# A change to a kernel

A Trainium2 kernel in raw Bass. Each change is traced through the code before it is run; then its result is given, and at the end why.

## The inputs

From the reference program:

~~~python
D_MODEL = 2048
BATCH = 1
SEQ = 256
DEPTH = 1
CHUNK = 64
N_META = 16
LEFT_PAD = CHUNK - N_META
Q_BLOCK = 128
MLA_HEADS = 16
Q_LORA = 512
KV_LORA = 512
QK_NOPE = 128
QK_ROPE = 64
V_HEAD = 128
MLA_WIDTH = MLA_HEADS * V_HEAD
MLA_SCALE = (QK_NOPE + QK_ROPE) ** -0.5
RET_HEADS = 8
RET_DK = 256
RET_DV = 256
RET_WIDTH = RET_HEADS * RET_DV
ROPE_BASE = 10000.0
IN_SIZES = (Q_LORA, KV_LORA, QK_ROPE, RET_HEADS * RET_DK, RET_HEADS * RET_DK, RET_WIDTH, RET_WIDTH, D_MODEL, D_MODEL)
IN_WIDTH = sum(IN_SIZES)
N_GROUPS = 4
EXPERTS_PER_GROUP = 8
N_EXPERTS = N_GROUPS * EXPERTS_PER_GROUP
TOP_K = 2
D_FF_EXPERT = 512
MOE_BLOCK = 128
ALPHA = (2.0 * DEPTH) ** 0.25
BETA = (8.0 * DEPTH) ** -0.25
LN_EPS = 1e-5
kernel_name = 'hybrid_mla_retention_hmoe_deepnorm'
_drawn_inputs = setup_inputs
def setup_inputs(seed: int = 0) -> dict:
    key = jax.random.key(seed)
    ks = jax.random.split(key, 24)
    f32 = jnp.float32
    def nrm(k, shape, scale):
        return jax.random.normal(k, shape, f32) * scale
    return {
        'x': nrm(ks[0], (BATCH, SEQ, D_MODEL), 1.0),
        'meta': nrm(ks[1], (N_META, D_MODEL), 1.0),
        'ln_in_g': 1.0 + nrm(ks[2], (D_MODEL,), 0.02),
        'ln_in_b': nrm(ks[3], (D_MODEL,), 0.02),
        'w_in': nrm(ks[4], (DEPTH, D_MODEL, IN_WIDTH), D_MODEL ** -0.5),
        'w_uq': nrm(ks[5], (DEPTH, Q_LORA, MLA_HEADS * (QK_NOPE + QK_ROPE)), Q_LORA ** -0.5),
        'w_ukv': nrm(ks[6], (DEPTH, KV_LORA, MLA_HEADS * (QK_NOPE + V_HEAD)), KV_LORA ** -0.5),
        'cq_g': 1.0 + nrm(ks[7], (DEPTH, Q_LORA), 0.02),
        'ckv_g': 1.0 + nrm(ks[8], (DEPTH, KV_LORA), 0.02),
        'ret_gn_g': 1.0 + nrm(ks[9], (DEPTH, RET_WIDTH), 0.02),
        'w_pa': nrm(ks[10], (DEPTH, MLA_WIDTH, D_MODEL), BETA * MLA_WIDTH ** -0.5),
        'w_pb': nrm(ks[11], (DEPTH, RET_WIDTH, D_MODEL), BETA * RET_WIDTH ** -0.5),
        'w_out': nrm(ks[12], (DEPTH, D_MODEL, D_MODEL), BETA * D_MODEL ** -0.5),
        'ln1_g': 1.0 + nrm(ks[13], (DEPTH, D_MODEL), 0.02),
        'ln1_b': nrm(ks[14], (DEPTH, D_MODEL), 0.02),
        'w_group': nrm(ks[15], (DEPTH, D_MODEL, N_GROUPS), D_MODEL ** -0.5),
        'b_group': nrm(ks[16], (DEPTH, N_GROUPS), 0.01),
        'w_expert': nrm(ks[17], (DEPTH, D_MODEL, N_EXPERTS), D_MODEL ** -0.5),
        'b_expert': nrm(ks[18], (DEPTH, N_EXPERTS), 0.01),
        'w1': nrm(ks[19], (DEPTH, N_EXPERTS, D_MODEL, D_FF_EXPERT), D_MODEL ** -0.5),
        'w3': nrm(ks[20], (DEPTH, N_EXPERTS, D_MODEL, D_FF_EXPERT), D_MODEL ** -0.5),
        'w2': nrm(ks[21], (DEPTH, N_EXPERTS, D_FF_EXPERT, D_MODEL), BETA * D_FF_EXPERT ** -0.5),
        'ln2_g': 1.0 + nrm(ks[22], (DEPTH, D_MODEL), 0.02),
        'ln2_b': nrm(ks[23], (DEPTH, D_MODEL), 0.02),
    }
def setup_inputs(seed=0):
    import zlib
    import numpy as np
    out = dict(_drawn_inputs(seed))
    spreads = {}
    factors = {'w_uq': 2.671,
     'cq_g': 8.0,
     'ckv_g': 8.0,
     'ret_gn_g': 32.166,
     'b_expert': 16.603,
     'ln2_g': 22.495,
     'ln2_b': 22.981,
     'b_group': 40.806}
    for name, (base, spread) in spreads.items():
        noise = np.random.default_rng([zlib.crc32(name.encode()), seed]).standard_normal(out[name].shape)
        drawn = base * np.exp(spread * noise) if base else spread * noise
        out[name] = __import__('jax').numpy.asarray(drawn.astype(out[name].dtype))
    for name, factor in factors.items():
        out[name] = (out[name] * factor).astype(out[name].dtype)
    return out
~~~

## The kernel

This version passes the check below. Parts that the changes do not touch are left out, as marked.

~~~python
from contextlib import ExitStack
import concourse.bass as bass
from concourse import mybir
F32 = mybir.dt.float32
F32R = mybir.dt.float32r
I32 = mybir.dt.int32
U32 = mybir.dt.uint32
ALU = mybir.AluOpType
ACT = mybir.ActivationFunctionType
AXX = mybir.AxisListType.X
P = 128
D_MODEL = 2048
KD = D_MODEL // P
N_META = 16
SEQ = 256
TT = SEQ // P
# ... lines 17 to 33 left out
N_EXP = N_GROUPS * PER_GROUP
FF = 512
KF = FF // P
SLOTS = 64
# ... lines 38 to 46 left out
N_KV = N_KR + 1
N_Q = N_KV + MLA_PAIRS
# ... lines 49 to 54 left out
def need(eng, sem, value):
    if not isinstance(value, int) or value > 0:
        eng.wait_ge(sem, value)
class Chain:
    def __init__(self, eng, sem):
        self.eng, self.sem, self.count, self.shift = eng, sem, 0, 0
    def after(self, ins):
        ins.then_inc(self.sem, 1)
        self.count += 1
        self.eng.wait_ge(self.sem, self.count + self.shift)
# ... lines 65 to 69 left out
def moe_trunk(nc, ins, out):
# ... lines 71 to 73 left out
    def place(name, shape, at, dtype=F32):
        size = 4
        for s in shape[1:]:
            size *= s
        assert base + at + size <= end, (name, base + at + size, end)
        return nc.alloc_sbuf_tensor_at(name, shape, dtype, offset=base + at)
    def sem(name):
        return ctx.enter_context(nc.semaphore(name))
    with ctx:
# ... lines 83 to 91 left out
        mrg = place("mrg", [P, TT, D_MODEL], 165888)
# ... lines 93 to 135 left out
        K0 = 204800
        ident = place("ident", [P, P], K0)
# ... lines 138 to 163 left out
        ps = ctx.enter_context(nc.psum_tensor("ps", [P, 8, 512], F32))
# ... lines 165 to 235 left out
        def rows(w, u, c0, width=512):
            return w[512 * u:512 * (u + 1), bass.ds(c0, width)].rearrange("(k p) n -> p k n", p=P)
# ... lines 238 to 246 left out
        PAIRS = N_EXP // 2
        SCRATCH_ROWS = 2 * SEQ
        OUTSIDE = 4 * SCRATCH_ROWS
        RING_AT = (32768, 49152, 0, 16384, 114688, 163840)
# ... lines 251 to 253 left out
        xs = place("xs", [P, TT, KD, P], 98304)
# ... lines 255 to 260 left out
        wr = place("wr", [P, KD, N_GROUPS + N_EXP], 199680)
        g1t = place("g1t", [P, KD], 201984)
        b1t = place("b1t", [P, KD], 202048)
        lgt = place("lgt", [N_GROUPS + N_EXP, SEQ], 199680)
        gwr = place("gwr", [P, KD, N_GROUPS + N_EXP], 202112)
        wsum = place("wsum", [P, 2, N_GROUPS + N_EXP], 204416)
        wsumb = place("wsumb", [P, 2, N_GROUPS + N_EXP], K0 + 3968)
        lraw = place("lraw", [P, TT, N_GROUPS + N_EXP], K0 + 4256)
        negmu = place("negmu", [P, TT], K0 + 4576)
# ... lines 270 to 276 stand in the diff
        ab = place("ab", [P, 2, FF], M0)
        sg = place("sg", [P, 4 * SLOTS], M0 + 4096)
        hv = place("hv", [P, KF, SLOTS], M0 + 5120)
        zeros = place("zeros", [P, 4 * SLOTS], 182272)
        pg = place("pg", [P, TT, 2 * SLOTS], M0 + 5120 + 1024)
# ... lines 282 to 299 left out
        before = place("before", [P, P], K0 + 3072)
        fold = place("fold", [P, SLOTS], K0 + 3584)
        order = place("order", [P, N_EXP], K0 + 3840)
        brt = place("brt", [P, N_GROUPS + N_EXP], K0 + 7616)
        nxf = place("nxf", [1, 4], K0 + 5664)
        nxi = place("nxi", [1, 4], K0 + 5696, I32)
# ... lines 306 to 313 stand in the diff
        s_h1 = sem("s_h1")
        s_ws = sem("s_ws")
        s_wsp = sem("s_wsp")
        s_wsc = sem("s_wsc")
        s_co = sem("s_co")
# ... lines 319 to 324 stand in the diff
        s_r1 = sem("s_r1")
        s_r2 = sem("s_r2")
        s_asg = sem("s_asg")
# ... lines 328 to 338 left out
        s_hm = sem("s_hm")
# ... lines 340 to 342 left out
        s_hp = sem("s_hp")
        s_hxh = sem("s_hxh")
        s_hxl = sem("s_hxl")
        s_pg = sem("s_pg")
        s_gt = sem("s_gt")
        s_xg = sem("s_xg")
        s_xgl = sem("s_xgl")
# ... lines 350 to 357 left out
        s_stc = sem("s_stc")
        s_own = sem("s_own")
# ... lines 360 to 372 left out
        w1, w3, w2 = ins["w1"][0], ins["w3"][0], ins["w2"][0]
# ... lines 374 to 389 left out
        def done(eng, turn, x):
            eng.wait_ge(s_used2, 24 * turn + x + 1)
        def body(first):
            return [*range(4), *range(4, 20)] if first else [*range(-4, 20)]
        def step(x, first):
            return x if first and x < 4 else x + 4
# ... lines 396 to 402 stand in the diff
        def sync_experts(sp):
            def load(turn, x, to, src):
                n = unit_no(turn, x)
                if n is None or n >= RING2:
                    done(sp, turn, x + LOAD2 - 1 - RING2)
                elif n < 4:
                    sp.wait_ge(s_ob, 2 * RET_PAIRS + 1)
                elif n < 8:
                    sp.wait_ge(s_wused, N_UNITS)
# ... lines 412 to 434 stand in the diff
                else:
                    down(turn, 12, 2 * p)
                    up(turn, 16, w3, 2 * p + 1)
            def one_round(turn, rounds):
                pair(turn, 0, first=True)
                with sp.Fori(1, PAIRS - 1) as p:
                    pair(turn + p, p)
                pair(turn + PAIRS - 1, PAIRS - 1, last=True)
                down(turn + PAIRS - 1, 20, N_EXP - 1)
                sp.wait_ge(s_all, rounds)
                for t in range(TT):
                    for r in range(2):
                        if isinstance(turn, int):
# ... lines 448 to 455 stand in the diff
            with sp.If(more > 0):
                with sp.Fori(0, more) as r:
                    sp.wait_ge(s_yy, TT * (r + 1))
                    one_round(PAIRS * (r + 1), r + 2)
            sp.dma_start(ln2g[:, :], ins["ln2_g"].broadcast_to([P, D_MODEL])).then_inc(s_ln2, 16)
            sp.dma_start(ln2b[:, :], ins["ln2_b"].broadcast_to([P, D_MODEL])).then_inc(s_ln2b, 16)
# ... lines 462 to 467 left out
        def stage_constants(pool):
# ... lines 469 to 481 left out
            nc.gpsimd.iota(tokm[:, :], [[P, TT]], -OUTSIDE, 1,
                           allow_small_or_imprecise_dtypes=True).then_inc(s_tok, 1)
        def pool_experts(pool):
            def scatter(filled, par):
                pool.wait_ge(s_h1, TT)
                pool.wait_ge(s_ye[par], filled)
# ... lines 488 to 498 stand in the diff
                if not isinstance(rounds, int):
                    pool.wait_ge(s_used2, 24 * PAIRS * rounds - 4)
                nc.gpsimd.tensor_tensor(marks[:, 5:6], half[:, 0:1], half[:, 0:1], ALU.mult).then_inc(s_all, 1)
            pairs(1, PAIRS)
# ... lines 503 to 509 left out
        def scalar_experts(act):
            def hi(turn, x):
# ... lines 512 to 514 left out
                if isinstance(turn, int) and 24 * turn + x <= HELD:
                    act.wait_ge(s_wused, N_UNITS)
                else:
# ... lines 518 to 524 stand in the diff
            def copy_up(turn, x, j, v):
                done(act, turn, x)
                need(act, s_hm, j)
                nc.scalar.activation(ab[:, v, :].rearrange("q (c p) -> q c p", c=KF),
                                     ps[:, v, :].rearrange("q (p c) -> q c p", c=KF),
                                     ACT.Copy).then_inc((s_ac, s_bc)[v], 1)
            def sigmoid(j):
                act.wait_ge(s_hm, j + 1)
                nc.scalar.activation(sg[:, :], ps[:, 6, 0:4 * SLOTS], ACT.Sigmoid).then_inc(s_sg, 1)
            def outputs(turn, x, j, par, before_):
# ... lines 535 to 537 left out
                nc.scalar.activation(yall[r, :].rearrange("p (b c) -> p b c", b=4), ps[r, 2:6, :],
                                     ACT.Copy, scale=wsc[r, par:par + 1]).then_inc(s_yc, 1)
            def last_outputs(turn):
                for c in range(2):
# ... lines 542 to 547 left out
                    nc.scalar.activation(yall[r, h].rearrange("p (b c) -> p b c", b=2), ps[r, b:b + 2, :],
                                         ACT.Copy, scale=wsc[r, 1:2]).then_inc((s_yh, s_yc)[c], 1)
            def pair(turn, par, first=False, early=None, last=False, rounds=None):
                for x in body(first):
# ... lines 552 to 572 left out
                    if k == (23 if last else 19):
                        outputs(turn, x, 2 * turn, 0, turn)
                    if k == 20 and last:
                        sigmoid(2 * turn + 1)
# ... lines 577 to 585 stand in the diff
            def one_round(turn, rounds, early=None):
                if not early:
                    for q in range(GQ):
# ... lines 589 to 593 left out
                with act.Fori(1, PAIRS // 2 - 1) as i:
# ... lines 595 to 605 left out
            for t in range(TT):
                act.wait_ge(s_h1, t + 1)
                nc.scalar.activation(xs[:, t, :, :], mrg[:, t, :].rearrange("q (p k) -> q k p", k=KD),
                                     ACT.Copy).then_inc(s_xs, 1)
# ... lines 610 to 625 left out
        def vector_experts(dve, own):
# ... lines 627 to 638 left out
            def stream(t):
                nc.vector.scalar_tensor_tensor(mrg[:, t, :], mrg[:, t, :], rstd[:, t:t + 1], ln1b[:, :], ALU.mult,
                                               ALU.add).then_inc(s_h1, 1)
            def gathered_rest(g, par, q, bank=None):
                dve.wait_ge(s_xg, GQ * g + q + 1)
                k = slice(4 * q, 4 * q + 4)
                nc.vector.tensor_tensor(xg[:, par, k, :, SLOTS:2 * SLOTS],
                                        ps[:, bank or 7 - q % 2, :].rearrange("p (k a s) -> p k a s", k=4, a=2),
                                        xg[:, par, k, :, 0:SLOTS].bitcast(F32), ALU.subtract).then_inc(s_xgl, 1)
# ... lines 648 to 684 left out
            own.after(nc.vector.scalar_tensor_tensor(r1[:, :, :], oh1[:, :, :], -4e30, r1[:, :, :], ALU.mult, ALU.add))
            first_max(r1[:, :, :], E, oh2[:, :, :], r2[:, :, :], rs[:, 8:10])
            routed.extend(range(begun + 1, own.count))
            nc.vector.tensor_tensor(asg[:, :, :], oh1[:, :, :], oh2[:, :, :], ALU.add).then_inc(s_asg, 1)
            dve.wait_ge(s_asg, 1)
            own.after(nc.vector.tensor_scalar(r1[:, :, :], asg[:, :, :], -1000.0, 1000.0, ALU.mult, ALU.add))
            dve.wait_ge(s_rank, 1)
            pr = ps[:, 6:8, 0:E]
# ... lines 693 to 704 stand in the diff
            nc.vector.tensor_reduce(rs[:, 18:19], r2[:, :, :].rearrange("p t e -> p (t e)"), AXX, ALU.max).then_inc(s_mxr, 1)
            lo(0, 2)
            for q in range(2, GQ):
# ... lines 708 to 719 left out
            def combine_weights():
# ... lines 721 to 732 left out
                own.after(nc.vector.tensor_tensor(rs[:, 16:18], ex[:, :, 0], ex[:, :, 1], ALU.add))
# ... lines 734 to 737 left out
                own.after(nc.vector.tensor_tensor(r2[:, :, :], oh2[:, :, :], ex[:, :, 1:2].broadcast_to([P, TT, E]), ALU.mult))
                own.after(nc.vector.tensor_tensor(wd[:, :, :, 0], wt[:, :, :], r2[:, :, :], ALU.add))
                dve.wait_ge(s_tok, 1)
# ... lines 741 to 747 stand in the diff
                ranks = rk_[:, :, bass.ds(2 * p, 2)].unsqueeze(3).broadcast_to([P, TT, 2, 2 * SLOTS])
                nc.vector.tensor_tensor(pd[:, :, :, :], slots, ranks, ALU.is_equal)
                nc.vector.tensor_copy(wdc[:, :, :, :], wd[:, :, bass.ds(2 * p, 2), :]).then_inc(s_pd, 1)
# ... lines 751 to 753 left out
            def product(j, par, before_):
# ... lines 755 to 763 left out
                nc.vector.tensor_tensor(hv[:, :, :], hv[:, :, :], b, ALU.mult).then_inc(s_hp, 1)
            def hidden_split(j, to=hx):
                dve.wait_ge(s_hp, j + 1)
# ... lines 767 to 770 left out
            def choices(t, rounds):
                for r in range(2):
                    dve.wait_ge(s_y[2 * t + r], 16 * rounds)
                nc.vector.tensor_tensor(acc[:, t, :], acc[:, t, :], yrow[:, t, 1, :], ALU.add).then_inc(s_yy, 1)
            def last_rest(turn, rounds):
                for c in range(2):
                    dve.wait_ge((s_yh, s_yc)[c], (rounds, 2 * turn + 2)[c])
# ... lines 778 to 782 left out
            def output_rest(j, par):
# ... lines 784 to 786 left out
                nc.vector.scalar_tensor_tensor(y, ps[r, 2:6, :], wsc[r, par:par + 1], y, ALU.mult,
                                               ALU.add).then_inc(s_ye[par], 1)
            def pair(turn, p, par, first=False, early=None, last=False):
                for x in body(first):
# ... lines 791 to 802 stand in the diff
                        early[k == 10]()
# ... lines 804 to 822 stand in the diff
                        lo(turn, x)
                pair(turn, 0, 0, first=True, early=early)
                if early:
                    dve.wait_ge(s_nx, 1)
                    more = dve.value_load(nxi[0:1, 0:1], min_val=0, max_val=ROUNDS - 1)
                with dve.Fori(0, PAIRS // 2 - 1) as i:
                    pair(turn + 1 + 2 * i, 1 + 2 * i, 1)
                    pair(turn + 2 + 2 * i, 2 + 2 * i, 0)
                pair(turn + PAIRS - 1, PAIRS - 1, 1, last=True)
# ... lines 832 to 836 left out
            with dve.If(more > 0):
                with dve.Fori(0, more) as r:
                    nc.vector.tensor_scalar_add(rk_[:, :, :], rk_[:, :, :], -float(SLOTS)).then_inc(s_next, 1)
# ... lines 840 to 847 left out
            def normal(t, c):
                h = slice(D_MODEL // 2 * c, D_MODEL // 2 * (c + 1))
                nc.vector.scalar_tensor_tensor(acc[:, t, h], acc[:, t, h], rstd[:, t:t + 1], ln2b[:, h], ALU.mult,
                                               ALU.add).then_inc(s_fin, 1)
# ... lines 852 to 855 left out
            nc.vector.scalar_tensor_tensor(acc[:, 0, 1536:], ps[:, FINAL_BANK[0][3], :], ALPHA, acc[:, 0, 1536:],
                                           ALU.mult, ALU.add).then_inc(s_acc, 1)
            dve.wait_ge(s_acc, 1)
            for c in range(4):
                collect(1, c)
                s = nc.vector.bn_stats(bst[:, 1, c, :], acc[:, 1, 512 * c:512 * (c + 1)])
                if c == 1:
                    dve.wait_ge(s_sum, 1)
                    nc.vector.tensor_scalar_mul(negmu[:, 0:1], mv[:, 0, 0:1], -1.0 / D_MODEL).then_inc(s_mean, 1)
# ... lines 865 to 869 left out
            nc.vector.tensor_scalar(var[:, 0:1], mv[:, 0, 1:2], 1.0 / D_MODEL, EPS, ALU.mult, ALU.add).then_inc(s_var, 1)
# ... lines 871 to 883 left out
        def tensor_experts(pe, turn_stream, logits):
# ... lines 885 to 893 left out
            for t in range(TT):
                m = nc.tensor.transpose(ps[:, 1, (N_GROUPS + N_EXP) * t:(N_GROUPS + N_EXP) * (t + 1)],
                                        lgt[:, P * t:P * (t + 1)], ident[0:N_GROUPS + N_EXP, 0:N_GROUPS + N_EXP])
# ... lines 897 to 900 left out
                keep_warm(1)
            pe.wait_ge(s_asg, 1)
            nc.tensor.matmul(ps[:, 6, 0:N_EXP], before[:, :], asg[:, 0, :], start=True, stop=True)
# ... lines 904 to 914 stand in the diff
                        m = nc.tensor.matmul(ps[:, bank, P * b:P * (b + 1)], xs[:, t, 4 * q + b, :], pg[:, t, :],
                                             start=t == 0, stop=t == 1, skip_group_check=True)
                m.then_inc(s_gt, 1)
            def unit(turn, x, pairs_, start, stop):
# ... lines 919 to 924 left out
                for i, (o, s, c) in enumerate(pairs_):
                    st, sp_ = (start and (i == 0 or not one)), (stop and (i == 3 or not one))
                    if raw:
                        m = nc.tensor.matmul(o, s.bitcast(F32), raw_of(turn, x)[:, c:c + 512], start=st, stop=sp_,
                                             skip_group_check=True)
                    else:
                        nc.tensor.matmul(o, s, wh2[:, x % HELD, c:c + 512], start=st, stop=False, skip_group_check=True)
                        m = nc.tensor.matmul(o, s, wl_of(turn, x)[:, c:c + 512], start=False, stop=sp_,
                                             skip_group_check=True)
                m.then_inc(s_used2, 1)
            def up(turn, x, u, v, par, a):
                o = ps[:, v, :]
# ... lines 937 to 943 stand in the diff
                for s, v in waits:
                    need(pe, s, v)
                for v in range(2):
                    for f in range(KF):
# ... lines 948 to 953 stand in the diff
                m.then_inc(s_hm, 1)
            def pair(turn, par, first=False, early=False, last=False, rounds=None):
                for x in body(first):
                    k = step(x, first)
                    j = 2 * turn
                    if early and k < 4:
                        pe.wait_ge(s_xgl, k + 1)
                    elif k == 0:
                        pe.wait_ge(s_xgl, GQ * turn + GQ)
                    if k == 0:
                        need(pe, s_ac, j)
                    if early and k == 8:
                        pe.wait_ge(s_mxr, 1)
                        nc.tensor.transpose(ps[0:1, 5, 0:P], rs[:, 18:19], ident[:, :]).then_inc(s_mxt, 1)
# ... lines 968 to 982 left out
                    if k < 4:
                        up(turn, x, u, 0, par, 0)
                    elif k < 8 or (20 <= k if last else 16 <= k < 20):
                        down(turn, x, u)
                    elif k < 12:
                        up(turn, x, u, 1, par, 0)
                    elif k < 16:
                        up(turn, x, u, 0, par, 1)
                    else:
# ... lines 992 to 1001 stand in the diff
                        pe.wait_ge(s_pd, turn + 1)
                        pe.wait_ge(s_hp, j)
                        for t in range(TT):
                            m = nc.tensor.transpose(ps[:, 7, P * t:P * (t + 1)],
                                                    pd[:, t, :, :].rearrange("p a s -> p (a s)")[:, SLOTS:3 * SLOTS],
                                                    ident[:, :])
# ... lines 1008 to 1014 stand in the diff
                                     start=True, stop=False, skip_group_check=True)
            def last_pair_back(t):
                for c in range(4):
                    nc.tensor.matmul(ps[:, FINAL_BANK[t][c], :], selt[:, P * t:P * (t + 1)], yall[:, 512 * c:512 * (c + 1)],
                                     start=False, stop=True, skip_group_check=True).then_inc(s_cmb, 1)
            def one_round(turn, rounds, early=False):
                if not early:
                    for q in range(GQ):
# ... lines 1023 to 1025 left out
                with pe.Fori(1, PAIRS // 2 - 1) as i:
                    pair(turn + 2 * i, 0)
                    pair(turn + 2 * i + 1, 1)
                pair(turn + PAIRS - 2, 0)
                pair(turn + PAIRS - 1, 1, last=True, rounds=rounds)
                last = turn + PAIRS - 1
                pe.wait_ge(s_hxl, 2 * last + 2)
                pe.wait_ge(s_hp, 2 * last + 2)
# ... lines 1034 to 1040 stand in the diff
                stream_back(1)
                last_pair_back(1)
            keep_warm(4, 0)
            pe.wait_ge(s_pg, 1)
            pe.wait_ge(s_xs, TT)
            for q in range(2):
                gather_blocks(q, FIRST_BANK[q])
# ... lines 1048 to 1060 left out
        def _(sp):
# ... lines 1062 to 1070 left out
            for c in range(2):
                sp.dma_start(unit_view(raw1, 0)[:, 2 * c:2 * c + 2, :],
                             rows(w_in, 0, C_CKV)[:, 2 * c:2 * c + 2, :]).then_inc((s_first, s_raw[0])[c], 16)
# ... lines 1074 to 1103 left out
            with sp.Fori(1, 4 + 1) as i:
# ... lines 1105 to 1107 left out
                sp.dma_start(yscr[bass.ds(P * i - P, P), :].rearrange("p (b c) -> p b c", c=4 * SLOTS),
                             zeros[:, :].unsqueeze(1).broadcast_to([P, KD // 2, 4 * SLOTS])).then_inc(s_zs, 16)
# ... lines 1110 to 1119 left out
        def _(act):
            def hi(n, turn=0):
# ... lines 1122 to 1125 left out
                nc.scalar.activation(wh[:, n % RING1, 0:c], raw1[:, n % RING1, 0:c], ACT.Copy).then_inc(s_wh, 1)
# ... lines 1127 to 1131 left out
            def latents(j, last):
                act.wait_ge(s_wused, last + 1)
# ... lines 1134 to 1141 left out
            def latent_hi(j, count):
                act.wait_ge(s_cn, KR * count)
                c = LAT_C0[j]
                nc.scalar.activation((cqh, ckh)[j][:, :, c:LT], csq[:, j, :, c:LT], ACT.Copy).then_inc(s_ch, 1)
            def key_copy(g):
                act.wait_ge(s_wused, N_KV + g + 1)
                b = 4 * (g % 2)
                nc.scalar.activation(kn[:, 2 * g:2 * g + 2, :], ps[:, b:b + 2, 0:LT], ACT.Copy).then_inc(s_kc, 1)
            def query_copy(g):
                act.wait_ge(s_wused, N_Q + g + 1)
                b = 2 * (g % 4)
                nc.scalar.activation(qro[:, 2 * g + 1, :], ps[:, b + 1, 0:SEQ], ACT.Copy).then_inc(s_qc, 1)
                nc.scalar.activation(qn[:, 2 * g:2 * g + 2, :], ps[:, b, :].rearrange("p (a q) -> p a q", a=2),
                                     ACT.Copy).then_inc(s_qc, 1)
# ... lines 1156 to 1163 left out
            def transposed(h):
# ... lines 1165 to 1167 left out
                nc.scalar.activation(ptm[0:2 * N_META, h % 2, :], ps[0:2 * N_META, 6 + h % 2, SEQ:2 * SEQ],
                                     ACT.Copy).then_inc(s_ptc, 1)
            def sigmoid_a(c):
                act.wait_ge(s_wused, N_GA + 4 * (c + 1))
                b = 2 * (c % 2)
                nc.scalar.activation(mrg[:, :, 512 * c:512 * (c + 1)], ps[:, b:b + 2, :], ACT.Sigmoid).then_inc(s_g, 1)
# ... lines 1174 to 1180 left out
            nc.scalar.activation(grow[:, :], ps[0:2 * KD, 7, 0:P], ACT.Copy).then_inc(s_gc0, 1)
            for c in range(2):
# ... lines 1183 to 1185 left out
                nc.scalar.activation(wh[:, 0, U // 2 * c:U // 2 * (c + 1)], raw1[:, 0, U // 2 * c:U // 2 * (c + 1)],
                                     ACT.Copy).then_inc((s_wh0, s_wh)[c], 1)
# ... lines 1188 to 1196 left out
            for n in range(N_GA):
# ... lines 1198 to 1203 left out
                if n == N_KV:
                    act.wait_ge(s_wused, N_KR + 1)
                    nc.scalar.activation(krt[:, :], ps[:, 4, 0:LT], ACT.Copy).then_inc(s_krc, 1)
# ... lines 1207 to 1233 left out
            def values(g, x):
                act.wait_ge(s_task, 10 * g + x + 1)
                if x < 2:
                    nc.scalar.activation(vn[:, x, :], ps[:, 6 + x, :], ACT.Copy).then_inc(s_vn, 1)
                else:
                    nc.scalar.activation(vnm[0:N_META, :], ps[0:N_META, 6, :], ACT.Copy).then_inc(s_vn, 1)
# ... lines 1240 to 1242 left out
            def retention(turn, first=False):
                for k in range(16):
                    hi(N_RET + k + 2, 4 * turn)
                    if k == 12:
                        act.wait_ge(s_wused, N_RET + 12 + 16 * turn)
                        act.wait_ge(s_rqr, turn + 1)
                        nc.scalar.activation(vt[:, :, :], ps[:, 2:6, 0:LT], ACT.Copy).then_inc(s_vt, 1)
# ... lines 1250 to 1269 left out
            for b in range(KD):
                act.wait_ge(s_mt, b + 1)
                nc.scalar.activation(oth[:, b, :], ps[:, b % 8, 0:SEQ], ACT.Copy).then_inc(s_mth, 1)
            def turned(j):
                act.wait_ge(s_yt, j + 1)
                act.wait_ge(s_rd, 4)
                nc.scalar.activation(yt[:, 4 * j:4 * j + 4, :],
                                     ps[:, 2 * j:2 * j + 2, :].rearrange("p b (k q) -> p (b k) q", k=2),
                                     ACT.Copy).then_inc(s_ytc, 1)
# ... lines 1279 to 1283 left out
            nc.scalar.activation(lgt[:, :], ps[0:N_GROUPS + N_EXP, 0, 0:SEQ], ACT.Copy).then_inc(s_lgc, 1)
            scalar_experts(act)
        @block.vector
        def _(dve):
# ... lines 1288 to 1332 left out
            def mean_square(j, count):
                dve.wait_ge(s_ss, count)
                c = LAT_C0[j]
                nc.vector.tensor_scalar(crs[:, j, c:LT], ps[:, SS_BANK[j], c:LT], 1.0 / RANK, EPS, ALU.mult,
                                        ALU.add).then_inc(s_sv, 1)
# ... lines 1338 to 1369 left out
            def rotary_queries(g):
# ... lines 1371 to 1375 left out
                nc.vector.tensor_tensor(dst, dst, raw, ALU.add).then_inc(s_qr, 1)
# ... lines 1377 to 1455 left out
            def merge_b(turn):
# ... lines 1457 to 1459 left out
                nc.vector.tensor_tensor(dst, dst, gtmp[:, :, :], ALU.add).then_inc(s_m, 1)
# ... lines 1461 to 1468 left out
            def rope(dst, banks, width, c0, done):
# ... lines 1470 to 1478 left out
                nc.vector.tensor_tensor(dst[:, :, 1, :], dst[:, :, 1, :], tb, ALU.add).then_inc(done, 1)
# ... lines 1480 to 1643 left out
        def _(pe):
# ... lines 1645 to 1709 left out
            for u in range(4):
                t_unit(N_CKV + u, 0, u, [(4 + b, 0, True) for b in range(4)], ready=4 * u,
                       turned=4 * u + 4 if u < 3 else None)
# ... lines 1713 to 1738 left out
            def values(g):
                n, bank = N_KV + g, 4 * (g % 2) + 2
# ... lines 1741 to 1744 left out
                for col, c, opens in ((0, X0, True), (2 * VH, X1, False)):
                    for k in range(4):
                        for j, (s, w) in enumerate(((ckh, w4[0]), (ckh, w4[1]), (ckl, w4[0]))):
                            nc.tensor.matmul(ps[:, bank, col:col + 2 * VH], s[:, k, c:c + P],
                                             w[:, k, :, NOPE:NOPE + VH],
                                             start=opens and k == 0 and j == 0, stop=k == 3 and j == 2,
                                             skip_group_check=True)
# ... lines 1752 to 1759 left out
            def queries(g):
                n, bank = N_Q + g, 2 * (g % 4)
# ... lines 1762 to 1768 left out
                for b, col, opens, part in ((0, 0, True, 0), (0, SEQ, False, 2), (1, 0, True, 1)):
                    for k in range(4):
                        c = 384 * k + P * part
                        for j, (w, s) in enumerate(((wh, cqh), (wh, cql), (wl, cqh))):
                            m = nc.tensor.matmul(ps[:, bank + b, col:col + SEQ], w[:, n % RING1, c:c + P], s[:, k, X0:LT],
                                                 start=opens and k == 0 and j == 0, stop=k == 3 and j == 2,
                                                 skip_group_check=True)
# ... lines 1776 to 1803 left out
            def weigh(h):
# ... lines 1805 to 1810 left out
                nc.tensor.matmul(o[:, P:SEQ], vx[:, 1, v], pt[:, h % 2, SEQ:3 * P], start=False, stop=True,
                                 skip_group_check=True).then_inc(s_pv, 1)
# ... lines 1813 to 1869 left out
            def ret_values(g, x):
                r, c0, bank = ((P, X0, 6), (P, X1, 7), (N_META, 0, 6))[x]
# ... lines 1872 to 1898 left out
            def retain(g, a):
                pe.wait_ge(s_std, 3 * g + 3)
                v = slice(DK * a, DK * (a + 1))
                for t in range(TT):
                    o = ps[:, 6 + a, DK * t:DK * (t + 1)]
                    nc.tensor.matmul(o, stm[:, a, P * t:P * (t + 1)], vnm[:, v], start=True, stop=False,
                                     skip_group_check=True)
                    m = nc.tensor.matmul(o, st[:, a, P * t:P * (t + 1)], vn[:, 0, v], start=False, stop=t == 0,
                                         skip_group_check=True)
                m = nc.tensor.matmul(o, st[:, a, 2 * P:3 * P], vn[:, 1, v], start=False, stop=True,
                                     skip_group_check=True)
# ... lines 1910 to 1976 left out
            for j in range(4):
                bank = 2 * j
# ... lines 1979 to 2057 left out
~~~

## The check

Each version is built for the chip and then run in the instruction-level simulator with its race detector on. The run must end, and the outputs must be finite and agree with the reference within bounds. A version can fail by a data race, a semaphore race, a deadlock, NaN or inf, wrong values, a read of memory that it has not written, or a refusal by the build. The simulator fills memory that was never written with NaN and refuses most reads of bytes that still belong to an earlier tile. The race detector takes semaphore waits and drains, with what follows from them, as order. Queue order serves between TensorE's matmuls and transposes, except in the row-tile case below; on another engine it does not order a compute instruction's write after an earlier compute instruction's read, whatever the distance. It also counts as data races, when nothing orders them, two engines on one PSUM bank and 32-partition quadrant, reads included; two matmuls from different row tiles of one tiling mode into one bank and quadrant; and two Pool instructions in which different Q7 cores both read or both write the same 16 partitions, the cores being counted from each operand's start partition. A wait on an engine's compute instruction covers its earlier compute instructions. Most reads of SBUF or PSUM bytes last written under another tensor's name are refused, padding included.

## Change 1, to the kernel above

~~~diff
--- before.py
+++ after.py
@@ -270,7 +270,8 @@
         yrow = place("yrow", [P, TT, 2, D_MODEL], RING_AT[0])
         acc = yrow[:, :, 0, :]
         selt = place("selt", [P, SEQ], 182272)
-        xn = place("xn", [P, TT, D_MODEL], 131072)
+        xn = place("xn", [P, TT, D_MODEL], RING_AT[3])
+        xrows = place("xrows", [P, KD, P], 98304)
         ln2g = place("ln2g", [P, D_MODEL], RING_AT[2])
         ln2b = place("ln2b", [P, D_MODEL], RING_AT[2] + 8192)
         M0 = 183296
@@ -306,8 +307,11 @@
         tokm = place("tokm", [P, TT], K0 + 5152)
         beyond = place("beyond", [P, 1], K0 + 5184)
         dest = place("dest", [P, 2], K0 + 5216, U32)
+        rowno = place("rowno", [P, 1], K0 + 5280, U32)
         wsc = place("wsc", [P, 2], K0 + 5248)
         gscr = nc.dram_tensor("gscr", (2, D_MODEL), F32).ap()
+        xscr = nc.dram_tensor("xscr", (SEQ, D_MODEL), F32).ap()
+        xnat = nc.dram_tensor("xnat", (SEQ, D_MODEL), F32).ap()
         yscr = nc.dram_tensor("yscr", (SCRATCH_ROWS, D_MODEL), F32).ap()
         s_c2 = sem("s_c2")
         s_tok = sem("s_tok")
@@ -319,6 +323,12 @@
         s_yt = sem("s_yt")
         s_ytc = sem("s_ytc")
         s_xs = sem("s_xs")
+        s_xst = sem("s_xst")
+        s_nat = sem("s_nat")
+        s_no = sem("s_no")
+        s_noc = sem("s_noc")
+        s_rows = sem("s_rows")
+        s_turned = sem("s_turned")
         s_lgt = sem("s_lgt")
         s_lgc = sem("s_lgc")
         s_lg = sem("s_lg")
@@ -396,7 +406,7 @@
         GQ = 4
         G_AT = (4, 8, 16, 20)
         FIRST_BANK = (7, 6, 5, 4)
-        G_FIRST = (8, 10, 16, 20)
+        G_FIRST = (16, 17, 19, 21)
         LAST_BANK = (0, 1, 6, 7)
         FINAL_BANK = ((2, 3, 4, 5), LAST_BANK)
         routed = []
@@ -412,23 +422,33 @@
                 elif n < 10:
                     sp.wait_ge(s_lgt, 1)
                 else:
-                    sp.wait_ge(s_xs, TT)
+                    sp.wait_ge(s_nat, 16 * TT)
                 sp.dma_start(to, src).then_inc(s_raw2[x % RING2 // LOAD2], 16)
-            def up(turn, x, w, e):
+            def up(turn, x, w, e, part=(0, 2)):
                 v = w[bass.ds(e, 1), :, :].rearrange("a (p k) n -> p (a k) n", p=P)
-                for u in (0, 2):
+                for u in part:
                     to = raw2[(x + u) % RING2 // 2]
                     load(turn, x + u, to[:, :, :].rearrange("p s (k n) -> p (s k) n", k=4), v[:, 4 * u:4 * u + 8, :])
             def down(turn, x, e):
                 v = w2[bass.ds(e, 1), :, :].rearrange("a (p c) n -> p (a c) n", p=P)
                 for c in (0, 2):
                     load(turn, x + c, raw2[(x + c) % RING2 // 2][:, :, :], v[:, c:c + 2, :])
+            def store_stream():
+                for t in range(TT):
+                    sp.wait_ge(s_xs, t + 1)
+                    sp.dma_start(xscr[P * t:P * (t + 1), :], xs[:, t, :, :].rearrange("q k p -> q (k p)")).then_inc(s_xst, 16)
+                    sp.dma_start(xnat[P * t:P * (t + 1), :], mrg[:, t, :]).then_inc(s_nat, 16)
             def pair(turn, p, first=False, last=False):
                 up(turn, 0 if first else -4, w1, 2 * p)
                 if not first:
                     down(turn, 0, 2 * p - 1)
                 up(turn, 4, w3, 2 * p)
-                up(turn, 8, w1, 2 * p + 1)
+                if first and isinstance(turn, int):
+                    up(turn, 8, w1, 2 * p + 1, (0,))
+                    store_stream()
+                    up(turn, 8, w1, 2 * p + 1, (2,))
+                else:
+                    up(turn, 8, w1, 2 * p + 1)
                 if last:
                     up(turn, 12, w3, 2 * p + 1)
                     down(turn, 16, 2 * p)
@@ -448,8 +468,10 @@
                             done(sp, turn + PAIRS - 1, 12 + 2 * t + r)
                         sp.dma_start(yrow[:, t, r, :],
                                      yscr[SEQ * r + P * t:SEQ * r + P * (t + 1), :]).then_inc(s_y[2 * t + r], 16)
-                if isinstance(turn, int):
-                    done(sp, turn + PAIRS - 1, 17)
+                for t in range(TT):
+                    if isinstance(turn, int):
+                        done(sp, turn + PAIRS - 1, 18 + t)
+                    sp.dma_start(xn[:, t, :], xnat[P * t:P * (t + 1), :]).then_inc(s_own, 16)
             one_round(0, 1)
             sp.wait_ge(s_nx, 1)
             more = sp.value_load(nxi[0:1, 0:1], min_val=0, max_val=ROUNDS - 1)
@@ -488,11 +510,23 @@
                 pool.indirect_dma_start(yscr[:, :], bass.IndirectOffsetOnAxis(dest[0:SLOTS, par:par + 1], 0),
                                         yall[own_rows(par), :], None, bounds_check=SCRATCH_ROWS - 1,
                                         oob_is_err=False).then_inc(s_scat[par], 16)
+            def rows(n, turned=None):
+                pool.wait_ge(s_xst, 16 * TT)
+                if isinstance(n, int):
+                    pool.wait_ge(s_noc, n)
+                    pool.wait_ge(s_gt, GQ)
+                else:
+                    pool.wait_ge(s_turned, turned)
+                pool.indirect_dma_start(xrows[:, :, :].rearrange("q k p -> q (k p)"), None, xscr[:, :],
+                                        bass.IndirectOffsetOnAxis(rowno[:, 0:1], 0), bounds_check=SEQ - 1,
+                                        oob_is_err=False).then_inc(s_rows, 16)
             def pairs(first, end):
                 with pool.Fori(first, end) as p:
                     scatter(p, 0)
+                    rows(p + 1, p)
                     scatter(p, 1)
             pool.wait_ge(s_zs, 16 * (SCRATCH_ROWS // P))
+            rows(1)
             def rows_there(rounds):
                 for par in range(2):
                     pool.wait_ge(s_scat[par], 16 * PAIRS * rounds - 16)
@@ -518,7 +552,12 @@
                     done(act, turn, x - HELD)
                 nc.scalar.activation(wh2[:, x % HELD, :], raw_of(turn, x), ACT.Copy).then_inc(s_wh2, 1)
             def gathered(g, par, q, bank=None):
-                act.wait_ge(s_gt, GQ * g + q + 1)
+                if isinstance(g, int) and g == 0:
+                    act.wait_ge(s_gt, q + 1)
+                elif q == GQ - 1:
+                    act.wait_ge(s_turned, g)
+                else:
+                    act.wait_ge(s_gt, (GQ - 1) * g + q + 2)
                 nc.scalar.activation(xg[:, par, 4 * q:4 * q + 4, :, 0:SLOTS],
                                      ps[:, bank or 7 - q % 2, :].rearrange("p (k a s) -> p k a s", k=4, a=2),
                                      ACT.Copy).then_inc(s_xg, 1)
@@ -577,9 +616,6 @@
                     if k == 10 and last:
                         act.wait_ge(s_st, rounds)
                         nc.scalar.activation(selt[:, :], ps[:, 7, 0:SEQ], ACT.Copy, scale=1.0 / ALPHA).then_inc(s_stc, 1)
-                    if k in (1, 10) and last:
-                        nc.scalar.activation(xn[:, k % 2, :].rearrange("q (p k) -> q k p", k=KD),
-                                             xs[:, k % 2, :, :], ACT.Copy).then_inc(s_own, 1)
                     for q in range(GQ):
                         if k == (G_FIRST if first else G_AT)[q] and not last:
                             gathered(turn + 1, 1 - par, q)
@@ -693,12 +729,19 @@
             own.after(nc.vector.tensor_tensor(rk_[:, :, 0:E], pr, r1[:, :, :], ALU.add))
             own.after(nc.vector.tensor_scalar_add(rk_[:, :, E:E + 2], rk_[:, :, 0:2], -float(SLOTS)))
             def gather_matrix(g, col):
-                need(dve, s_gt, GQ * g)
+                if isinstance(g, int) and g == 1:
+                    dve.wait_ge(s_gt, GQ)
+                need(dve, s_no, g - 1)
                 slots = slots2[:, :].rearrange("p (a s) -> p a s", a=2).unsqueeze(1).broadcast_to([P, TT, 2, SLOTS])
                 ranks = rk_[:, :, bass.ds(col, 2)].unsqueeze(3).broadcast_to([P, TT, 2, SLOTS])
                 nc.vector.tensor_tensor(pg[:, :, :].rearrange("p t (a s) -> p t a s", a=2), slots, ranks,
                                         ALU.is_equal).then_inc(s_pg, 1)
+            def row_numbers(n, bank):
+                dve.wait_ge(s_no, n)
+                need(dve, s_rows, 16 * (n - 1))
+                nc.vector.tensor_tensor(rowno[:, 0:1], ps[:, bank, 2:3], beyond[:, :], ALU.add).then_inc(s_noc, 1)
             gather_matrix(0, 0)
+            own.after(nc.vector.memset(beyond[:, :], float(OUTSIDE)))
             own.after(nc.vector.scalar_tensor_tensor(r2[:, :, :], rk_[:, :, 0:E], 1.0, asg[:, :, :], ALU.add, ALU.mult))
             for q in range(2):
                 gathered_rest(0, 0, q, FIRST_BANK[q])
@@ -741,7 +784,6 @@
                 own.after(nc.vector.scalar_tensor_tensor(wd[:, :, :, 1], oh2[:, :, :], float(SEQ),
                                                          tokm[:, :].unsqueeze(2).broadcast_to([P, TT, E]),
                                                          ALU.mult, ALU.add))
-                own.after(nc.vector.memset(beyond[:, :], float(OUTSIDE)))
             def select(turn, p):
                 need(dve, s_hm, 2 * turn)
                 slots = slots2[:, :].unsqueeze(1).unsqueeze(1).broadcast_to([P, TT, 2, 2 * SLOTS])
@@ -791,12 +833,16 @@
                     k = step(x, first)
                     if k == (11 if first else 5):
                         select(turn, p)
-                    if k == 2 and first:
+                    if k == 1 and first:
                         gather_matrix(turn + 1, 2 * p + 2)
+                    if k == 8 and first:
+                        row_numbers(turn + 1, 3)
+                        gather_matrix(turn + 2, 2 * p + 4)
                     if k == 20 and last:
                         product(2 * turn + 1, 1, turn)
                         hidden_split(2 * turn + 1, hx2)
                     if k == 13 and early:
+                        row_numbers(turn + 2, 7)
                         hidden(2 * turn, 0, turn)
                     lo(turn, x + HELD)
                     if k in (3, 10) and early:
@@ -804,19 +850,20 @@
                     if k == 0 and not first:
                         hidden(2 * turn - 1, 1, turn - 1)
                     if k == 1 and not first and not last:
-                        gather_matrix(turn + 1, 2 * p + 2)
+                        gather_matrix(turn + 2, 2 * p + 4)
                     for q in range(GQ):
                         if k == (G_FIRST if first else G_AT)[q] and not last:
                             gathered_rest(turn + 1, 1 - par, q)
                     if k == 7 and not first:
                         output_rest(2 * turn - 1, 1)
                     if k == 12 and not early:
+                        if not last:
+                            row_numbers(turn + 2, 7)
                         hidden(2 * turn, 0, turn)
                     if k == (23 if last else 19):
                         output_rest(2 * turn, 0)
             def one_round(turn, rounds, early=None):
                 if not early:
-                    gather_matrix(turn, 0)
                     for q in range(GQ):
                         gathered_rest(turn, 0, q)
                     for x in range(HELD):
@@ -904,11 +951,19 @@
             nc.tensor.matmul(ps[:, 7, 0:N_EXP], ones[:, :], asg[:, 0, :], start=True, stop=False)
             nc.tensor.matmul(ps[:, 7, 0:N_EXP], before[:, :], asg[:, 1, :], start=False, stop=True).then_inc(s_rank, 1)
             def gather(g, q, *waits):
-                pe.wait_ge(s_pg, g + 1)
+                pe.wait_ge(s_rows, 16 * g)
                 for s, v in waits:
                     need(pe, s, v)
                 need(pe, s_xgl, GQ * g + max(q - 1, 0))
-                gather_blocks(q, 7 - q % 2)
+                for b in range(4):
+                    m = nc.tensor.transpose(ps[:, 7 - q % 2, P * b:P * (b + 1)], xrows[:, 4 * q + b, :], ident[:, :])
+                m.then_inc(s_turned if q == GQ - 1 else s_gt, 1)
+            def number_rows(n, bank):
+                pe.wait_ge(s_pg, n + 1)
+                for t in range(TT):
+                    m = nc.tensor.matmul(ps[:, bank, 2:3], pg[:, t, :], tokm[:, t:t + 1], start=t == 0, stop=t == 1,
+                                         skip_group_check=True)
+                m.then_inc(s_no, 1)
             def gather_blocks(q, bank):
                 for b in range(4):
                     for t in range(TT):
@@ -937,7 +992,7 @@
                 unit(turn, x, [(o, xg[:, par, 4 * u + k, a, :], 512 * k) for k in range(4)], u == 0, u == 3)
             def down(turn, x, c, banks=(2, 3, 4, 5), of=hx):
                 unit(turn, x, [(ps[:, banks[nb], :], of[:, c, :], 512 * nb) for nb in range(4)], c == 0, c == 3)
-            def mix(turn, j, a, *waits):
+            def mix(turn, j, a, *waits, number=False):
                 pe.wait_ge(s_ac, j + 1)
                 pe.wait_ge(s_bc, j + 1)
                 pe.wait_ge(s_pd, turn + 1)
@@ -948,6 +1003,8 @@
                         c = SLOTS * (4 * v + f)
                         nc.tensor.matmul(ps[:, 6, c:c + SLOTS], ab[:, v, P * f:P * (f + 1)], fold[:, :],
                                          start=True, stop=True, skip_group_check=True)
+                if number:
+                    number_rows(turn + 2, 7)
                 for t in range(TT):
                     m = nc.tensor.matmul(ps[:, 7, 0:2], pd[:, t, a, :], wdc[:, t, a, :], start=t == 0, stop=t == 1,
                                          skip_group_check=True)
@@ -992,10 +1049,14 @@
                         up(turn, x, u, 1, par, 1)
                     if early and k < 2:
                         gather_blocks(2 + k, FIRST_BANK[2 + k])
+                    if first and k == 3:
+                        pe.wait_ge(s_tok, 1)
+                        number_rows(turn + 1, 3)
                     if k == 0 and not first:
                         mix(turn - 1, j - 1, 1)
                     if k == (14 if early else 12):
-                        mix(turn, j, 0, *([(s_hp, j), (s_stc, rounds)] if last else [(s_xgl, GQ * (turn + 1) + 2)]))
+                        mix(turn, j, 0, *([(s_hp, j), (s_stc, rounds)] if last else
+                                          [(s_xgl, GQ * (turn + 1) + (0 if first else 2))]), number=not last)
                     if k == 20 and last:
                         mix(turn, j + 1, 1, (s_hp, j + 1))
                     if k == 8 and last:
@@ -1008,7 +1069,7 @@
                         m.then_inc(s_st, 1)
                     for q in range(GQ):
                         if k == (G_FIRST if first else G_AT)[q] and not last:
-                            gather(turn + 1, q, (s_hp, j if q < 2 else j + 1))
+                            gather(turn + 1, q, (s_hp, j if q < 2 and not first else j + 1))
             def stream_back(t):
                 for c in range(4):
                     nc.tensor.matmul(ps[:, FINAL_BANK[t][c], :], ident[:, :], xn[:, t, 512 * c:512 * (c + 1)],
@@ -1034,7 +1095,7 @@
                 for c in range(KF):
                     down(last, 20 + c, c, LAST_BANK, hx2)
                 pe.wait_ge(s_ye[0], last + 1)
-                pe.wait_ge(s_own, 2 * rounds)
+                pe.wait_ge(s_own, 16 * TT * rounds)
                 stream_back(0)
                 pe.wait_ge(s_ye[1], last + 1)
                 last_pair_back(0)
~~~

### Trace

1. The hunks in order.
   - `xn` moves from 131072 to `RING_AT[3]` = 16384. New `xrows` [P, KD, P] sits at 98304, where `xs` starts.
   - New `rowno` (4 bytes at K0+5280), DRAM `xscr` and `xnat`, and semaphores `s_xst`, `s_nat`, `s_no`, `s_noc`, `s_rows`, `s_turned`.
   - `G_FIRST` becomes (16, 17, 19, 21).
   - SP: `store_stream` copies `xs` to `xscr` and `mrg` to `xnat`. The last ring wait becomes `s_nat`. `xn` is loaded from `xnat`, counted by `s_own`.
   - Pool: `rows` gathers rows of `xscr` by `rowno` into `xrows`.
   - ACT: `gathered` gets new counts, and the `xn` copies go.
   - DVE: `row_numbers` is new. `gather_matrix` runs up to two pairs ahead, and the `beyond` memset moves earlier.
   - PE: `gather` transposes `xrows`. `number_rows` writes bank 3 or bank 7, column 2, the latter inside `mix`. The `s_own` count changes.

2. `xn` space. It covers 16384 to 32768, ring pair 3, whose units have x mod 12 of 6 and 7. The last users are x = 18 and 19. The static round waits `done(..., 18 + t)` before each half. In a dynamic round, `s_all` follows `s_used2 >= 24 * PAIRS * rounds - 4`, which is x = 19 of the last pair. The reload does not hit live weights.

3. `mrg` and ring pair 5. Pair 5 covers 163840 to 180224 and overlaps `mrg` at 165888. Its first load is x = 10, issued after `store_stream`, and it waits `s_nat >= 32`. Both reads of `mrg` are then complete, and so are the `xnat` writes that the later `xn` loads read. `s_xs` follows from `s_h1`, so `mrg` is final when stored. Closed.

4. Are the row numbers right? `tokm` is token − 2048. A filled slot sums to token − 2048 and an empty one to 0. Adding `beyond` = 2048 gives the token or 2048, and 2048 exceeds SEQ−1 = 255. The layout agrees too: `xscr` row q holds (k p), and transposing `xrows[:, 4q+b, :]` gives [p, slot], the shape that `gather_blocks` produced.

5. `pg` counts. g = 0, 1, 2 take `s_pg` to 1, 2, 3.
   - At k = 1 of the first pair, g = 1 waits `s_gt >= 4`, the end of the old gathers.
   - PE at k = 3 runs `number_rows(1, 3)` with `s_pg >= 2`.
   - DVE at k = 8 waits `s_no >= 1`, reads bank 3, and builds g = 2.
   - PE at k = 14 needs `s_pg >= 3`.
   - In a middle pair (turn = 5), g = 7 waits `s_no >= 6` before overwriting.
   - In pair 14, column 2·14+4 = 32 selects the appended next-round ranks, and n = 16.
   The counts agree.

6. `s_gt` now gets 4 from g = 0 and 3 from each later g. For g = 1, `gathered` waits 5, 6, 7 and then `s_turned >= 1`. For g = 2 it waits 8, 9, 10 and then `s_turned >= 2`. Consistent.

7. Is `rowno` ready in `rows(p + 1, p)`, which does not wait `s_noc`? The last transpose of g = p waits `s_hp >= 2(p-1)+1`. That product follows `row_numbers(p+1)` on DVE at k = 12 or 13, so `s_turned >= p` carries the order. Overwriting `rowno` waits `s_rows >= 16(n-1)`, and overwriting `xrows` waits for the transposes. No cycle shows in pair 0: `row_numbers(2)` needs `s_rows >= 16`, which needs `s_noc`, `s_gt` and `s_xst`, and `s_zs` ahead of them on Pool.

8. Bank 3 in pair 0. DVE reads `ps[:, 3, 2:3]` at k = 8. PE next writes bank 3 in `down` from k = 16. Those matmuls multiply `hx`, made by DVE after its k = 13 step and so after that read. The exact waits are in left-out lines, but a `down` that is ordered after its own operand is ordered after the read as well.

9. Bank 7 inside `mix`. The printed order on PE is:
   `if number: number_rows(turn + 2, 7)`
   then at once
   `m = nc.tensor.matmul(ps[:, 7, 0:2], pd[:, t, a, :], wdc[:, t, a, :], ...)` for both t.
   `number_rows` attaches `s_no` to its own second matmul. Nothing on PE waits between that and the two matmuls into columns 0:2.
   On DVE, `row_numbers(turn + 2, 7)` does `dve.wait_ge(s_no, n)`, then `need(dve, s_rows, 16 * (n - 1))`, then reads `ps[:, 7, 2:3]`.
   With turn = 0 and n = 2, `s_no` reaches 2 when the column 2 matmuls end, and `s_rows >= 16` concerns the earlier first gather. Neither covers the following column 0:2 matmuls. `s_hm` does, and `hidden` follows `row_numbers` at k = 13.

10. Does another DVE wait cover it? The earlier waits at k ≤ 13 include `s_wh2` of weight units, `s_no` 1, `s_xg` of finished gathers and `s_hm` up to 2·turn, and none of them covers these matmuls. This mix brings `s_hm` to 2·turn+1. PE has no wait on `s_noc` before the matmuls. So a VectorE read and TensorE writes share bank 7 on all four quadrants in either order.
   Disjoint columns do not help: the Trainium skill's PSUM page says collisions go by bank and quadrant, and that a matmul against a reader there raises an error. The check counts it likewise. This recurs in every pair but the last of a round.

11. `xrows` contents. The first gather skips rows whose number is 2048. With 512 assignments over 32 experts, about 16 of each expert's 64 slots fill, so most partitions of `xrows` receive nothing. Every write of this new name is printed, and none initialises it. The bytes were last written as `xs`. The transposes in `gather(1, 0)` at k = 16 read all 128 partitions. The values would be finite stale stream rows whose results are dropped. Whether the check refuses such a read is left open here. It comes after the mix of k = 14.

12. `beyond` is written once behind `own.after`, before `row_numbers(1)`. `xs` is overwritten only after `s_xst >= 32` and `s_gt >= 4`. Both close.

13. Weighing. The bank 7 conflict needs only the printed lines and is first met in pair 0 at k = 14, ahead of the first `xrows` transpose at k = 16. It is unordered whatever the timing. The unwritten rows of `xrows` rank second. The forecast is a data race on PSUM bank 7 between `row_numbers(2, 7)` and the weight matmuls of `mix`.

Verdict before the run: it fails with a data race (chance of passing: 8 in 100).

### Result

The version failed with a data race.

~~~text
PsumBankConflict: PSUM bank conflict (core 0): DVE READ(ps) and the earlier PE WRITE(ps) both use PSUM bank 7, partitions 0-31, and nothing orders them: the earlier instruction is PE instruction #6478 and engine DVE is only synchronized with PE instructions through #6476.
Prior Instruction I-11529 :  PE Matmult out=[dt.float32@ps_set+3584:[[4096, 128], [1, 2]]] in=[dt.float32@wdc_164_set+4:[[8, 128], [1, 2]], dt.float32@pd_163_set+256:[[512, 128], [1, 128]]] start_tensor_calc=False stop_tensor_calc=True tile_size=(128, 128) tile_position=(0, 0)  update:S[s_hm]++1
Current Instruction I-4969 : DVE TensorTensor wait:S[s_rows]>=16 out=[dt.uint32@rowno_190_set:[[1, 128], [1, 1]]] in=[dt.float32@ps_set+3586:[[4096, 128], [1, 1]], dt.float32@beyond_188_set:[[1, 128], [1, 1]]] op=AluOpType.add  update:S[s_noc]++1
~~~

## Trying a fix

Steps 9 and 10 found it: PE #6478 is the weight matmul with `s_hm`; DVE's `row_numbers(2, 7)` at `ps_set+3586` knows only #6476, through `s_no`. The numbering must finish last in `mix`. Step 11's skipped rows need valid numbers too, so `row_numbers` clamps them.

~~~diff
--- before.py
+++ after.py
@@ -740,5 +740,6 @@
                 dve.wait_ge(s_no, n)
                 need(dve, s_rows, 16 * (n - 1))
-                nc.vector.tensor_tensor(rowno[:, 0:1], ps[:, bank, 2:3], beyond[:, :], ALU.add).then_inc(s_noc, 1)
+                nc.vector.tensor_scalar(rowno[:, 0:1], ps[:, bank, 2:3], float(OUTSIDE), float(SEQ - 1), ALU.add,
+                                        ALU.min).then_inc(s_noc, 1)
             gather_matrix(0, 0)
             own.after(nc.vector.memset(beyond[:, :], float(OUTSIDE)))
@@ -1004,10 +1005,10 @@
                         nc.tensor.matmul(ps[:, 6, c:c + SLOTS], ab[:, v, P * f:P * (f + 1)], fold[:, :],
                                          start=True, stop=True, skip_group_check=True)
-                if number:
-                    number_rows(turn + 2, 7)
                 for t in range(TT):
                     m = nc.tensor.matmul(ps[:, 7, 0:2], pd[:, t, a, :], wdc[:, t, a, :], start=t == 0, stop=t == 1,
                                          skip_group_check=True)
                 m.then_inc(s_hm, 1)
+                if number:
+                    number_rows(turn + 2, 7)
             def pair(turn, par, first=False, early=False, last=False, rounds=None):
                 for x in body(first):
~~~

With the numbering last, `s_no` covers both weight matmuls, and the next bank 7 write waits `s_hp`, signalled after DVE's read. Clamping sends empty slots to row 255, so the gather fills all 128 partitions of `xrows` with finite data; their outputs are likely still dropped by zero weights and outside destinations. The remaining risks are a bank 7 reader on ACT in a left-out line, released by `s_hm`, and a further hidden fault. Passing is somewhat likelier than not. Chance of passing: 66 in 100.

The patched version passed the check.

The pass confirms the bank 7 cure: `s_no` now follows the weight matmuls. It was not run on a chip. "The numbering must finish last" is too strong: a DVE wait on `s_hm` would do. "need valid numbers too" is unproven; the clamp, untested alone, gives up skipping empty slots. What becomes of their rows rests partly on left-out lines.

## Why change 1 failed

The check's rule decides: two engines on one PSUM bank and 32-partition quadrant conflict unless ordered, whatever the columns. Before the change, no column 2 result in bank 7 was signalled ahead of the matmuls that raise `s_hm`. On a chip, where the read and the writes overlap in time, the Trainium skill's PSUM page reports `PSUM_COLLISION`, status 1004 and mostly wrong data for colliding readers; here that reader produces gather row numbers.

The trace in hindsight. Step 9 decided it, and step 10 excluded the other waits. The result confirms that turn 0 meets the fault first. Step 11's doubt is not settled by the patched version: it clamps the numbers, so every partition of `xrows` is written, and its pass cannot tell whether skipped rows would have failed. Step 8 leaned partly on left-out waits of `down`; the patched version keeps the bank 3 call and passed.

Step 7 holds for the middle pairs but likely not for the first pair of a later round, whose Pool loop is left out. There `row_numbers(turn + 1, 3)` comes at k = 8, while the gather that raises `s_turned` likely stands at the round's start, in left-out lines. `rows(p + 1, p)` could then read `rowno` too early. Waiting `s_noc` in both branches would close it. The patch leaves `rows` as it was, and no result shows whether a later round ran.

To carry over. When a new result is placed in spare columns of a PSUM bank, check that every later matmul into that bank and quadrant is ordered with the result's reader on another engine, either before the read or after it. A wait for the matmul that produced the result does not cover the later ones.
